# Macaron FFN, conv and RG-LRU hybrid mixer, FFN, final RMSNorm

A Trainium2 kernel in Tile, and a series of changes to it. Each change is traced through the code, then its result is given.

The kernel keeps the 512 tokens of the residual in four SBUF tiles `xt` and holds the normalised, transposed activations as a rounded part `h_hi` and a remainder `h_lo`. The dense weights arrive as slabs on the sync queue, are split the same way into `hl`, and each of their products is three matmuls per contraction tile, accumulated in PSUM. `run` walks a list `u` of units, each a function, mostly of matmuls, with a slab and an evacuation where it has them, and between matmuls and evacuation it advances generators in `chains` and `convs` that hold the norms before the mixer and the second FFN, the 31-tap convolution, the layernorm and the recurrence. Tiles made by `const` sit in pool `cp`, slabs in `wp`, and the other SBUF tiles in `sp`, mostly under shared tags such as `act`, `gbc` and `sg`. Semaphores come from the tracked reads and writes of the tiles, and a tile whose tag has no free slot waits until an earlier tile has had its last access.

## The reference

~~~python
import jax, jax.numpy as jnp
from jax import lax
import numpy as np
D_MODEL = 1024
BATCH = 1
SEQ = 512
DEPTH = 1
D_MIX = D_MODEL
W_CONV = D_MIX // 2
W_LRU = D_MIX - W_CONV
N_CONV_GROUPS = 8
N_LRU_HEADS = 8
LRU_HEAD_DIM = W_LRU // N_LRU_HEADS
CONV_WIDTH = 31
LRU_CONV_WIDTH = 4
LRU_C = 8.0
D_FF = 2816
FFN_RES_SCALE = 0.5
RMS_EPS = 1e-6
LN_EPS = 1e-5
kernel_name = "macaron_conformer_conv_rglru_hybrid"
def rmsnorm(x, g):
    xf = x.astype(jnp.float32)
    y = xf * lax.rsqrt(jnp.mean(xf * xf, axis=-1, keepdims=True) + RMS_EPS)
    return (y * g.astype(jnp.float32)).astype(x.dtype)
def layernorm(x, g, b):
    xf = x.astype(jnp.float32)
    mu = jnp.mean(xf, axis=-1, keepdims=True)
    xc = xf - mu
    var = jnp.mean(xc * xc, axis=-1, keepdims=True)
    y = xc * lax.rsqrt(var + LN_EPS)
    return (y * g.astype(jnp.float32) + b.astype(jnp.float32)).astype(x.dtype)
def swiglu_ffn(x, w_gate, w_up, w_down):
    return (jax.nn.silu(x @ w_gate) * (x @ w_up)) @ w_down
def causal_depthwise_conv(x, w, b):
    k = w.shape[0]
    c = x.shape[-1]
    out = lax.conv_general_dilated(
        x, w[:, None, :].astype(x.dtype), window_strides=(1,), padding=[(k - 1, 0)],
        dimension_numbers=("NWC", "WIO", "NWC"), feature_group_count=c)
    return out + b.astype(x.dtype)
def block_diag_linear(x, w, b):
    bsz, s, _ = x.shape
    xh = x.reshape(bsz, s, N_LRU_HEADS, LRU_HEAD_DIM)
    y = jnp.einsum("bshi,hij->bshj", xh, w.astype(x.dtype))
    return y.reshape(bsz, s, W_LRU) + b.astype(x.dtype)
def rg_lru(x, w_a, b_a, w_x, b_x, lam):
    xf = x.astype(jnp.float32)
    r = jax.nn.sigmoid(block_diag_linear(x, w_a, b_a).astype(jnp.float32))
    i = jax.nn.sigmoid(block_diag_linear(x, w_x, b_x).astype(jnp.float32))
    log_a = -LRU_C * r * jax.nn.softplus(-lam.astype(jnp.float32))
    a = jnp.exp(log_a)
    mult = jnp.sqrt(-jnp.expm1(2.0 * log_a))
    bterm = mult * (i * xf)
    def combine(lhs, rhs):
        a1, b1 = lhs
        a2, b2 = rhs
        return a1 * a2, a2 * b1 + b2
    _, h = lax.associative_scan(combine, (a, bterm), axis=1)
    return h.astype(x.dtype)
def hybrid_mixer(h, w_in, conv_dw, conv_dw_bias, conv_ln_g, conv_ln_b,
                 lru_conv_w, lru_conv_b, lru_w_a, lru_b_a, lru_w_x, lru_b_x, lru_lambda, w_out):
    z = h @ w_in
    c_val, c_gate, r_x, r_gate = jnp.split(
        z, [W_CONV, 2 * W_CONV, 2 * W_CONV + W_LRU], axis=-1)
    u = c_val * jax.nn.sigmoid(c_gate)
    u = causal_depthwise_conv(u, conv_dw, conv_dw_bias)
    u = jax.nn.silu(layernorm(u, conv_ln_g, conv_ln_b))
    xr = causal_depthwise_conv(r_x, lru_conv_w, lru_conv_b)
    yr = rg_lru(xr, lru_w_a, lru_b_a, lru_w_x, lru_b_x, lru_lambda)
    yr = yr * jax.nn.gelu(r_gate, approximate=True)
    return jnp.concatenate([u, yr], axis=-1) @ w_out
def setup_inputs(seed: int = 0) -> dict:
    key = jax.random.key(seed)
    ks = jax.random.split(key, 32)
    f32 = jnp.float32
    nrm = lambda k, shape, scale: jax.random.normal(k, shape, f32) * scale
    gain = lambda k, n: 1.0 + 0.02 * jax.random.normal(k, (n,), f32)
    d_in = 2 * W_CONV + 2 * W_LRU
    u = jax.random.uniform(ks[20], (W_LRU,), f32, 0.9, 0.999)
    a0 = u ** (1.0 / LRU_C)
    lru_lambda = jnp.log(a0) - jnp.log1p(-a0)
    return {
        "x": jax.random.normal(ks[0], (BATCH, SEQ, D_MODEL), f32),
        "ffn1_norm": gain(ks[1], D_MODEL),
        "ffn1_w_gate": nrm(ks[2], (D_MODEL, D_FF), D_MODEL ** -0.5),
        "ffn1_w_up": nrm(ks[3], (D_MODEL, D_FF), D_MODEL ** -0.5),
        "ffn1_w_down": nrm(ks[4], (D_FF, D_MODEL), D_FF ** -0.5),
        "mix_norm": gain(ks[5], D_MODEL),
        "w_in": nrm(ks[6], (D_MODEL, d_in), D_MODEL ** -0.5),
        "conv_dw": nrm(ks[7], (CONV_WIDTH, W_CONV), CONV_WIDTH ** -0.5),
        "conv_dw_bias": nrm(ks[8], (W_CONV,), 0.02),
        "conv_ln_g": gain(ks[9], W_CONV),
        "conv_ln_b": nrm(ks[10], (W_CONV,), 0.02),
        "lru_conv_w": nrm(ks[11], (LRU_CONV_WIDTH, W_LRU), LRU_CONV_WIDTH ** -0.5),
        "lru_conv_b": nrm(ks[12], (W_LRU,), 0.02),
        "lru_w_a": nrm(ks[13], (N_LRU_HEADS, LRU_HEAD_DIM, LRU_HEAD_DIM), LRU_HEAD_DIM ** -0.5),
        "lru_b_a": nrm(ks[14], (W_LRU,), 0.02),
        "lru_w_x": nrm(ks[15], (N_LRU_HEADS, LRU_HEAD_DIM, LRU_HEAD_DIM), LRU_HEAD_DIM ** -0.5),
        "lru_b_x": nrm(ks[16], (W_LRU,), 0.02),
        "lru_lambda": lru_lambda,
        "w_out": nrm(ks[17], (D_MIX, D_MODEL), D_MIX ** -0.5),
        "ffn2_norm": gain(ks[18], D_MODEL),
        "ffn2_w_gate": nrm(ks[19], (D_MODEL, D_FF), D_MODEL ** -0.5),
        "ffn2_w_up": nrm(ks[21], (D_MODEL, D_FF), D_MODEL ** -0.5),
        "ffn2_w_down": nrm(ks[22], (D_FF, D_MODEL), D_FF ** -0.5),
        "final_norm": gain(ks[23], D_MODEL),
    }
def reference(x, ffn1_norm, ffn1_w_gate, ffn1_w_up, ffn1_w_down, mix_norm, w_in,
              conv_dw, conv_dw_bias, conv_ln_g, conv_ln_b, lru_conv_w, lru_conv_b,
              lru_w_a, lru_b_a, lru_w_x, lru_b_x, lru_lambda, w_out,
              ffn2_norm, ffn2_w_gate, ffn2_w_up, ffn2_w_down, final_norm):
    for _ in range(DEPTH):
        x = x + FFN_RES_SCALE * swiglu_ffn(rmsnorm(x, ffn1_norm), ffn1_w_gate, ffn1_w_up, ffn1_w_down)
        x = x + hybrid_mixer(rmsnorm(x, mix_norm), w_in, conv_dw, conv_dw_bias, conv_ln_g, conv_ln_b,
                             lru_conv_w, lru_conv_b, lru_w_a, lru_b_a, lru_w_x, lru_b_x,
                             lru_lambda, w_out)
        x = x + FFN_RES_SCALE * swiglu_ffn(rmsnorm(x, ffn2_norm), ffn2_w_gate, ffn2_w_up, ffn2_w_down)
    return rmsnorm(x, final_norm)
_drawn_inputs = setup_inputs
def setup_inputs(seed=0):
    import zlib
    import numpy as np
    out = dict(_drawn_inputs(seed))
    spreads = {}
    factors = {'ffn1_norm': 5.973,
     'mix_norm': 4.944,
     'conv_dw_bias': 30.064,
     'conv_ln_g': 50.944,
     'conv_ln_b': 56.488,
     'lru_b_a': 32.127,
     'lru_b_x': 23.253,
     'ffn2_norm': 8.0,
     'final_norm': 8.474,
     'lru_conv_b': 3.748}
    for name, (base, spread) in spreads.items():
        noise = np.random.default_rng([zlib.crc32(name.encode()), seed]).standard_normal(out[name].shape)
        drawn = base * np.exp(spread * noise) if base else spread * noise
        out[name] = __import__('jax').numpy.asarray(drawn.astype(out[name].dtype))
    for name, factor in factors.items():
        out[name] = (out[name] * factor).astype(out[name].dtype)
    return out
~~~

## The kernel

This version passes the check below.

~~~python
from contextlib import ExitStack
import concourse.bass as bass
import concourse.tile as tile
from concourse import mybir
from concourse.masks import make_identity
from concourse._compat import with_exitstack
F32 = mybir.dt.float32
F32R = mybir.dt.float32r
AF = mybir.ActivationFunctionType
ALU = mybir.AluOpType
P = 128
D = 1024
KT = 8
FF = 2816
FT = 22
T = 512
NA = 10
NB = FT - NA
NG = 7
NG2A = 10
ND = 5
HT = 256
RAW_BUFS = 3
HL_BUFS = 5
ACT_BUFS = 19
AHEAD = (5, 4, 3)
POOL_AHEAD = 4.0
DVE_AHEAD = 1.0
RMS_EPS = 1e-6
LN_EPS = 1e-5
(P_DW, P_DWB, P_LNG, P_LNB, P_LW, P_LCB, P_BA, P_BX, P_LAM, P_N) = (
    0, 31, 32, 33, 34, 38, 39, 40, 41, 42)
@with_exitstack
def layer_kernel(ctx: ExitStack, tc, x, gains, w_g1, w_u1, w_d1a, w_d1b, w_in,
                 chan, w_a, w_x, w_out, w_g2, w_u2, w_d2a, w_d2b, out):
    nc = tc.nc
    V, S, G, PE = nc.vector, nc.scalar, nc.gpsimd, nc.tensor
    cp = ctx.enter_context(tc.tile_pool(name="cp", bufs=1))
    wp = ctx.enter_context(tc.tile_pool(name="wp", bufs=4))
    sp = ctx.enter_context(tc.tile_pool(name="sp", bufs=2))
    pd = ctx.enter_context(tc.tile_pool(name="pd", bufs=4, space=bass.MemoryType.PSUM))
    pp = ctx.enter_context(tc.tile_pool(name="pp", bufs=4, space=bass.MemoryType.PSUM))
    uid = [0]
    def nm(s):
        uid[0] += 1
        return f"{s}_{uid[0]}"
    def const(shape, name, dt=F32):
        return cp.tile(shape, dt, name=name, tag=name)
    xt = [const([P, D], f"xt{t}") for t in range(4)]
    h_hi = const([P, KT, T], "h_hi", F32R)
    h_lo = const([P, KT, T], "h_lo", F32R)
    ident = const([P, P], "ident")
    ones = const([P, P], "ones")
    neghalf = const([P, 1], "neghalf")
    lneps = const([P, 1], "lneps")
    ch = const([P, 4, P_N], "ch")
    bd = const([P, 2, 4, P], "bd")
    nsp = const([P, 4], "nsp")
    psp = const([P, 4], "psp")
    ub = const([P, 4, 30 + T], "ub")
    rxb = const([P, 4, 3 + T], "rxb")
    hlast = const([P, 4], "hlast")
    for t in range(4):
        nc.sync.dma_start(xt[t], x[t * P:(t + 1) * P, :])
    def load_gain(i):
        g = sp.tile([P, D], F32, name=nm("gbc"), tag="gbc", bufs=1)
        nc.sync.dma_start(g, gains[i:i + 1, :].broadcast_to([P, D]))
        return g
    clock = {"pe": 0.0, "dve": 0.0, "pool": 0.0}
    chains, convs, done = [], [], {}
    def dve(us):
        clock["dve"] = max(clock["dve"], clock["pe"] - 3.0) + us
    def slab_load(st, src):
        st["raw"] = wp.tile([P, D], F32, name=nm("raw"), tag="raw", bufs=RAW_BUFS)
        nc.sync.dma_start(st["raw"], src)
    def slab_hi(st):
        st["hl"] = wp.tile([P, 2, D], F32R, name=nm("hl"), tag="hl", bufs=HL_BUFS)
        S.copy(st["hl"][:, 0, :], st["raw"])
    def slab_lo(st, shared):
        eng = V
        if shared:
            clock["pool"] = max(clock["pool"], clock["pe"])
            if clock["pool"] - clock["pe"] < POOL_AHEAD:
                eng = G
                clock["pool"] += 2.4
        if eng is V:
            dve(1.15)
        eng.tensor_sub(st["hl"][:, 1, :], st["raw"], st["hl"][:, 0, :].bitcast(F32))
    def step_chains():
        for c in list(chains):
            if next(c, None) is None:
                chains.remove(c)
    def step_convs():
        while convs and clock["dve"] < clock["pe"] + DVE_AHEAD:
            us = next(convs[0], None)
            if us is None:
                convs.pop(0)
            else:
                dve(us)
    def need(key):
        while key not in done:
            assert chains or convs, key
            clock["pe"] += 2.0
            step_chains()
            step_convs()
        return done[key]
    def run(units, held):
        order = [i for i, x in enumerate(units) if x[0] is not None]
        st = [dict() for _ in order]
        put = [0, 0, 0]
        nth = 0
        for i, (src, shared, us, mm, evac) in enumerate(units):
            for stage, ahead in ((0, AHEAD[0]), (1, AHEAD[1]), (2, AHEAD[2])):
                most = HL_BUFS if i < held else len(order)
                while put[stage] < min(nth + ahead + 1, most):
                    q = put[stage]
                    if stage == 0:
                        slab_load(st[q], units[order[q]][0])
                    elif stage == 1:
                        slab_hi(st[q])
                    else:
                        slab_lo(st[q], units[order[q]][1])
                    put[stage] += 1
            hl = None
            if src is not None:
                hl = st[nth]["hl"]
                nth += 1
            mm(hl)
            clock["pe"] += us
            if us:
                step_chains()
                step_convs()
            if evac is not None:
                evac()
    def mm_feat(ps, hl, t0, n):
        w = hl.rearrange("p s (k f) -> p s k f", k=KT)
        seq = [(0, h_hi), (0, h_lo), (1, h_hi)]
        for s, (a, h) in enumerate(seq):
            for k in range(KT):
                PE.matmul(ps, w[:, a, k, :], h[:, k, t0:t0 + n],
                          start=(s == 0 and k == 0), stop=(s == 2 and k == KT - 1))
    def side_tile(name):
        if "free" in done:
            return pd.tile([P, T], F32, name=nm(name), tag="pd")
        return pp.tile([P, T], F32, name=nm(name), tag="pg")
    def m4(name, dt=F32):
        return sp.tile([P, 4, HT], dt, name=nm(name), tag="act", bufs=ACT_BUFS)
    def norm_stats(t):
        xn = sp.tile([P, D], F32, name=nm("xn"), tag="act", bufs=ACT_BUFS)
        ss = sp.tile([P, 2], F32, name=nm("ss"), tag="ss", bufs=4)
        S.activation(xn, xt[t], AF.Square, scale=1.0 / 32.0, accum_out=ss[:, 0:1])
        G.tensor_scalar_add(ss[:, 0:1], ss[:, 0:1], RMS_EPS)
        G.tensor_tensor(out=ss[:, 1:2], in0=ss[:, 0:1], in1=neghalf, op=ALU.pow)
        return xn, ss
    def norm_scale(t, xs, g):
        xn, ss = xs
        V.scalar_tensor_tensor(out=xn, in0=xt[t], scalar=ss[:, 1:2], in1=g,
                               op0=ALU.mult, op1=ALU.mult)
        dve(1.2)
    def transposed(t, xs):
        pts = []
        for hf in range(2):
            pt = side_tile("ptr").rearrange("p (a b) -> p a b", a=4)
            for k in range(4):
                PE.transpose(pt[:, k, :], xs[0][:, (hf * 4 + k) * P:(hf * 4 + k + 1) * P], ident)
            dst = (slice(None), slice(hf * 4, hf * 4 + 4), slice(t * P, (t + 1) * P))
            S.copy(h_hi[dst], pt)
            pts.append((pt, dst))
        return pts
    def transposed_lo(pts):
        for pt, dst in pts:
            V.tensor_sub(h_lo[dst], pt, h_hi[dst].bitcast(F32))
            dve(0.66)
    def norm_chain(toks, g):
        xs = [norm_stats(t) for t in toks]
        yield 1
        for t, x_ in zip(toks, xs):
            norm_scale(t, x_, g)
        yield 1
        p0 = transposed(toks[0], xs[0])
        yield 1
        transposed_lo(p0)
        p1 = transposed(toks[1], xs[1])
        yield 1
        transposed_lo(p1)
    def ffn_units(acts, j, wg, wu, parts, shared=False):
        box = {}
        def gate(t0, n, hl):
            if hl is not None:
                box["g"] = hl
            pg = pp.tile([P, T], F32, name=nm("pgate"), tag="pg")
            mm_feat(pg[:, :n], box["g"], t0, n)
            box["pg"] = pg
        def gate_out(t0, n):
            pg = box["pg"]
            sg = sp.tile([P, T], F32, name=nm("sg"), tag="sg", bufs=2)
            S.activation(sg[:, :n], pg[:, :n], AF.Silu)
            box["s"] = sg
        def up(t0, n, hl):
            if hl is not None:
                box["u"] = hl
            pu = pp.tile([P, T], F32, name=nm("pup"), tag="pg")
            mm_feat(pu[:, :n], box["u"], t0, n)
            box["pu"] = pu
        def up_out(t0, n):
            pu = box["pu"]
            sg = box["s"]
            act = acts[j]
            V.tensor_mul(sg[:, :n], pu[:, :n], sg[:, :n])
            S.copy(act[:, 0, t0:t0 + n], sg[:, :n])
            V.tensor_sub(act[:, 1, t0:t0 + n], sg[:, :n], act[:, 0, t0:t0 + n].bitcast(F32))
            dve(0.8 if n == 256 else 1.3)
        out_ = []
        for i, (t0, n) in enumerate(parts):
            us = 5.12 * n / 512
            out_.append((wg[j] if i == 0 else None, shared, us,
                         lambda hl, t0=t0, n=n: gate(t0, n, hl),
                         lambda t0=t0, n=n: gate_out(t0, n)))
            out_.append((wu[j] if i == 0 else None, shared, us,
                         lambda hl, t0=t0, n=n: up(t0, n, hl),
                         lambda t0=t0, n=n: up_out(t0, n)))
        return out_
    def new_act(_=None):
        return sp.tile([P, 2, T], F32R, name=nm("act"), tag="act", bufs=ACT_BUFS)
    class Acts(dict):
        def __missing__(self, j):
            self[j] = new_act()
            return self[j]
    def mm_tok(ps, ahi, alo, whi, wlo, first, last):
        PE.matmul(ps, ahi, whi, start=first, stop=False)
        PE.matmul(ps, ahi, wlo, start=False, stop=False)
        PE.matmul(ps, alo, whi, start=False, stop=last)
    def add_res(t, oh, ps, scale):
        sl = xt[t][:, oh * 512:(oh + 1) * 512]
        V.scalar_tensor_tensor(out=sl, in0=ps, scalar=scale, in1=sl,
                               op0=ALU.mult, op1=ALU.add)
        dve(0.66)
    def pd_tile():
        return pd.tile([P, 512], F32, name=nm("pd"), tag="pd")
    def down_a_units(wd, acts):
        box = {}
        def unit(oh, kp, hl):
            if kp == 0:
                box["ps"] = [pd_tile() for _ in range(4)]
            ps = box["ps"]
            hv = hl.rearrange("p s (j d) -> p s j d", j=2)
            for j in range(2):
                k = 2 * kp + j
                for t in range(4):
                    ts_ = slice(t * P, (t + 1) * P)
                    mm_tok(ps[t], acts[k][:, 0, ts_], acts[k][:, 1, ts_],
                           hv[:, 0, j, :], hv[:, 1, j, :], k == 0, k == NA - 1)
        def fin(oh):
            for t in range(4):
                add_res(t, oh, box["ps"][t], 0.5)
        return [(wd[oh, kp], False, 5.12, lambda hl, oh=oh, kp=kp: unit(oh, kp, hl),
                 (lambda oh=oh: fin(oh)) if kp == NA // 2 - 1 else None)
                for oh in range(2) for kp in range(NA // 2)]
    def pair_units(ws, n, left, toks, scale, shared, after):
        box = {}
        def unit(k, hl):
            if k == 0:
                done.pop("free", None)
                box["ps"] = [[pd_tile() for _ in range(2)] for _ in range(2)]
            ps = box["ps"]
            for i in range(2):
                hi, lo = left(k, i)
                for oh in range(2):
                    os_ = slice(oh * 512, (oh + 1) * 512)
                    mm_tok(ps[i][oh], hi, lo, hl[:, 0, os_], hl[:, 1, os_], k == 0, k == n - 1)
        def fin():
            for i, t in enumerate(toks):
                for oh in range(2):
                    add_res(t, oh, box["ps"][i][oh], scale)
            done["free"] = True
            after()
        return [(ws[k], shared, 2.56, lambda hl, k=k: unit(k, hl), fin if k == n - 1 else None)
                for k in range(n)]
    def down_b_units(wd, acts, toks, shared, after):
        def left(k, i):
            ts_ = slice(toks[i] * P, (toks[i] + 1) * P)
            return acts[k][:, 0, ts_], acts[k][:, 1, ts_]
        return pair_units(wd, NB, left, toks, 0.5, shared, after)
    def out_units(half, after):
        def left(c, i):
            hi, lo = need(f"y{half}" if c < 4 else f"u{half}{c - 4}")
            ts_ = slice(i * P, (i + 1) * P)
            return hi[:, c % 4, ts_], lo[:, c % 4, ts_]
        return pair_units([w_out[(c + 4) % 8] for c in range(8)], 8, left, (2 * half, 2 * half + 1), 1.0, True, after)
    def par(c, i):
        return ch[:, c, i:i + 1]
    def pz_tile(hl, half):
        pz = pp.tile([P, T], F32, name=nm("pz"), tag="pg")
        mm_feat(pz[:, :HT], hl, half * HT, HT)
        return pz[:, :HT]
    def zc_units(half):
        out_ = []
        for c in range(4):
            box = {}
            def gate(hl, box=box):
                box["pz"] = pz_tile(hl, half)
            def gate_out(box=box):
                box["s"] = sp.tile([P, T], F32, name=nm("sgc"), tag="sg", bufs=2)
                S.activation(box["s"][:, :HT], box["pz"], AF.Sigmoid)
            def val(hl, box=box):
                box["pv"] = pz_tile(hl, half)
            def val_out(c=c, box=box):
                o = 30 + half * HT
                V.tensor_mul(ub[:, c, o:o + HT], box["pv"], box["s"][:, :HT])
                dve(0.4)
                if c == 1:
                    convs.append(conv31(half))
                if c == 3:
                    done["zc" + str(half)] = True
            out_.append((w_in[4 + c], True, 2.56, gate, gate_out))
            out_.append((w_in[c], True, 2.56, val, val_out))
        return out_
    def rx_units(half):
        box = {}
        def unit(c, hl):
            if c == 0:
                box["xr"] = m4("xr")
            box["pz"] = pz_tile(hl, half)
        def unit_out(c):
            xr, pz = box["xr"], box["pz"]
            S.activation(xr[:, c, :], pz, AF.Identity, scale=par(c, P_LW + 3),
                         bias=par(c, P_LCB))
            S.copy(rxb[:, c, 3 + half * HT:3 + half * HT + HT], pz)
            for k in range(3):
                V.scalar_tensor_tensor(
                    out=xr[:, c, :], in0=rxb[:, c, half * HT + k:half * HT + k + HT],
                    scalar=par(c, P_LW + k), in1=xr[:, c, :], op0=ALU.mult, op1=ALU.add)
                dve(0.4)
            if c == 3:
                chains.append(lru(xr, half))
        return [(w_in[8 + c], True, 2.56, lambda hl, c=c: unit(c, hl), lambda c=c: unit_out(c)) for c in range(4)]
    def rg_units(half):
        def unit(c, hl):
            if c == 0:
                box["gl"] = m4("gl")
            box["pz"] = pz_tile(hl, half)
        def unit_out(c):
            pz = box["pz"]
            S.activation(box["gl"][:, c, :], pz, AF.Gelu_apprx_tanh)
            if c == 3:
                done["gl" + str(half)] = box["gl"]
        box = {}
        return [(w_in[12 + c], True, 2.56, lambda hl, c=c: unit(c, hl), lambda c=c: unit_out(c)) for c in range(4)]
    def conv31(half):
        cv = m4("cv")
        accs = [pp.tile([P, 2, HT], F32, name=nm("pc"), tag="pg") for _ in range(2)]
        for c2 in range(2):
            for j in range(31):
                for i in range(2):
                    c = 2 * c2 + i
                    acc = accs[i][:, c2, :]
                    src = ub[:, c, half * HT + j:half * HT + j + HT]
                    if j == 0:
                        V.tensor_scalar(out=acc, in0=src, scalar1=par(c, P_DW),
                                        scalar2=par(c, P_DWB), op0=ALU.mult, op1=ALU.add)
                    else:
                        V.scalar_tensor_tensor(out=cv[:, c, :] if j == 30 else acc,
                                               in0=src, scalar=par(c, P_DW + j),
                                               in1=acc, op0=ALU.mult, op1=ALU.add)
                    yield 0.4
        chains.append(layernorm(cv, half))
    def layernorm(cv, half):
        yield 1
        pmu = side_tile("pmu")
        for c in range(4):
            PE.matmul(pmu[:, :HT], ones, cv[:, c, :], start=(c == 0), stop=(c == 3))
        yield 1
        V.tensor_sub(cv, cv, pmu[:, None, :HT].broadcast_to([P, 4, HT]))
        dve(1.2)
        sq = m4("sq")
        S.activation(sq, cv, AF.Square)
        yield 1
        pvar = side_tile("pvar")
        for c in range(4):
            PE.matmul(pvar[:, :HT], ones, sq[:, c, :], start=(c == 0), stop=(c == 3))
        rs = sp.tile([P, T], F32, name=nm("rs"), tag="sg", bufs=2)
        S.activation(rs[:, :HT], pvar[:, :HT], AF.Sqrt, bias=lneps)
        yield 1
        V.reciprocal(rs[:, :HT], rs[:, :HT])
        V.tensor_mul(cv, cv, rs[:, None, :HT].broadcast_to([P, 4, HT]))
        dve(2.8)
        yield 1
        hi, lo = m4("uhi", F32R), m4("ulo", F32R)
        for c in range(4):
            S.activation(cv[:, c, :], cv[:, c, :], AF.Silu,
                         scale=par(c, P_LNG), bias=par(c, P_LNB))
            S.copy(hi[:, c, :], cv[:, c, :])
        yield 1
        for c in range(4):
            V.tensor_sub(lo[:, c, :], cv[:, c, :], hi[:, c, :].bitcast(F32))
            dve(0.4)
            done[f"u{half}{c}"] = (hi, lo)
            if c % 2:
                yield 1
    def lru(xr, half):
        r, i_ = m4("r"), m4("i")
        yield 1
        for c in range(4):
            pga = side_tile("pga").rearrange("p (a b) -> p a b", a=2)
            for gi in range(2):
                PE.matmul(pga[:, gi, :], bd[:, gi, c, :], xr[:, c, :], start=True, stop=True)
            S.activation(r[:, c, :], pga[:, 0, :], AF.Sigmoid, bias=par(c, P_BA))
            S.activation(i_[:, c, :], pga[:, 1, :], AF.Sigmoid, bias=par(c, P_BX))
            yield 1
        G.tensor_mul(xr, xr, i_)
        clock["pool"] += 2.4
        while "zc1" not in done:
            yield 1
        th = m4("th")
        for c in range(4):
            S.activation(th[:, c, :], r[:, c, :], AF.Tanh, scale=psp[:, c:c + 1])
            S.activation(r[:, c, :], r[:, c, :], AF.Exp, scale=nsp[:, c:c + 1])
            if c % 2:
                yield 1
        S.activation(i_, r, AF.Square)
        yield 1
        V.scalar_tensor_tensor(out=th, in0=i_, scalar=1.0, in1=th, op0=ALU.add, op1=ALU.mult)
        dve(1.2)
        yield 1
        S.activation(th, th, AF.Sqrt)
        yield 1
        G.tensor_mul(xr, xr, th)
        clock["pool"] += 2.4
        yield 1
        yield 1
        for c in range(4):
            V.tensor_tensor_scan(th[:, c, :], r[:, c, :], xr[:, c, :],
                                 0.0 if half == 0 else hlast[:, c:c + 1], ALU.mult, ALU.add)
            dve(0.4)
        if half == 0:
            V.tensor_copy(hlast, th[:, :, HT - 1])
        while "gl" + str(half) not in done:
            yield 1
        V.tensor_mul(th, th, done["gl" + str(half)])
        dve(1.15)
        hi, lo = m4("yhi", F32R), m4("ylo", F32R)
        S.copy(hi, th)
        yield 1
        V.tensor_sub(lo, th, hi.bitcast(F32))
        dve(1.15)
        done["y" + str(half)] = (hi, lo)
    def softplus_consts():
        lam = ch[:, :, P_LAM]
        tt = [sp.tile([P, 4], F32, name=nm("sc"), tag=f"sc{i}", bufs=1) for i in range(5)]
        na, e, s, s2, q = tt
        V.tensor_scalar_mul(na, lam, -1.0)
        V.tensor_max(e, lam, na)
        S.activation(e, e, AF.Exp, scale=-1.0)
        V.tensor_scalar_add(s, e, 2.0)
        V.reciprocal(s, s)
        V.tensor_mul(s, e, s)
        V.tensor_mul(s2, s, s)
        V.tensor_scalar_mul(q, s2, 1.0 / 21.0)
        for n in (19, 17, 15, 13, 11, 9, 7, 5, 3):
            V.scalar_tensor_tensor(out=q, in0=q, scalar=1.0 / n, in1=s2,
                                   op0=ALU.add, op1=ALU.mult)
        V.scalar_tensor_tensor(out=q, in0=q, scalar=1.0, in1=s, op0=ALU.add, op1=ALU.mult)
        V.tensor_scalar_max(na, na, 0.0)
        V.scalar_tensor_tensor(out=q, in0=q, scalar=2.0, in1=na, op0=ALU.mult, op1=ALU.add)
        V.tensor_scalar_mul(psp, q, 8.0)
        V.tensor_scalar_mul(nsp, q, -8.0)
    G.memset(neghalf, -0.5)
    make_identity(nc, ident)
    gains_of = {1: load_gain(0)}
    def mixer_params(_):
        G.memset(ones, 1.0 / 512.0)
        G.memset(lneps, LN_EPS)
        G.memset(bd, 0.0)
        G.memset(ub[:, :, 0:30], 0.0)
        G.memset(rxb[:, :, 0:3], 0.0)
        nc.sync.dma_start(ch, chan)
        for i, w in enumerate((w_a, w_x)):
            wv = w.rearrange("(c e) i j -> e i c j", e=2)
            nc.sync.dma_start(bd[0:64, i, :, 0:64], wv[0])
            nc.sync.dma_start(bd[64:128, i, :, 64:128], wv[1])
        softplus_consts()
        gains_of[2] = load_gain(1)
    def gain3(_):
        gains_of[3] = load_gain(2)
    def first_norm(toks):
        for _ in norm_chain(toks, gains_of[1]):
            pass
    def then(n, toks):
        return lambda: chains.append(norm_chain(toks, gains_of[n]))
    def do(fn):
        return [(None, False, 0.0, fn, None)]
    u = []
    a1, b1, a2, b2 = Acts(), Acts(), Acts(), Acts()
    A, B, ALL = (0, HT), (HT, HT), (0, T)
    early = [ffn_units(a1, j, w_g1, w_u1, [A, B]) for j in range(2)]
    u += early[0][:1] + do(lambda _: first_norm((2, 3))) + early[0][1:2] + early[1][:2]
    u += early[0][2:] + early[1][2:]
    n_early = len(u)
    for j in range(2, NA):
        u += ffn_units(a1, j, w_g1, w_u1, [ALL])
    u += down_a_units(w_d1a, a1)
    u += do(mixer_params)
    for j in range(NB):
        u += ffn_units(b1, j, w_g1[NA:], w_u1[NA:], [ALL])
    u += down_b_units(w_d1b, b1, (0, 1), False, then(2, (0, 1)))
    db = down_b_units(w_d1b, b1, (2, 3), True, then(2, (2, 3)))
    u += db[:ND] + zc_units(0) + db[ND:]
    u += do(gain3)
    u += rx_units(0) + zc_units(1) + rg_units(0) + rx_units(1)
    u += out_units(0, then(3, (0, 1))) + rg_units(1)
    for j in range(NG):
        u += ffn_units(a2, j, w_g2, w_u2, [A], True)
    u += out_units(1, then(3, (2, 3)))
    for j in range(NG, NG2A):
        u += ffn_units(a2, j, w_g2, w_u2, [A], True)
    for j in range(NG2A, NA):
        u += ffn_units(a2, j, w_g2, w_u2, [ALL])
    for j in range(NG2A):
        u += ffn_units(a2, j, w_g2, w_u2, [B])
    u += down_a_units(w_d2a, a2)
    for j in range(NB):
        u += ffn_units(b2, j, w_g2[NA:], w_u2[NA:], [ALL])
    last = {}
    def final(k, hl):
        if k == 0:
            last["ps"] = [[pd_tile(), pd_tile()] for _ in range(2)] + [
                [pp.tile([P, 512], F32, name=nm("pdl"), tag="pg") for _ in range(2)]
                for _ in range(2)]
            last["g"] = load_gain(3)
        last[k] = hl
        if k < NB - 4:
            for t in range(4):
                for oh in range(2):
                    final_mm(t, oh, k)
        elif k == NB - 1:
            for t in range(4):
                for oh in range(2):
                    for kk in range(NB - 4, NB):
                        final_mm(t, oh, kk)
            for t in range(4):
                for oh in range(2):
                    add_res(t, oh, last["ps"][t][oh], 0.5)
                xs = norm_stats(t)
                norm_scale(t, xs, last["g"])
                nc.sync.dma_start(out[t * P:(t + 1) * P, :], xs[0])
    def final_mm(t, oh, k):
        ts_, os_ = slice(t * P, (t + 1) * P), slice(oh * 512, (oh + 1) * 512)
        mm_tok(last["ps"][t][oh], b2[k][:, 0, ts_], b2[k][:, 1, ts_],
               last[k][:, 0, os_], last[k][:, 1, os_], k == 0, k == NB - 1)
    u += [(w_d2b[k], False, 5.12, lambda hl, k=k: final(k, hl), None) for k in range(NB)]
    first_norm((0, 1))
    run(u, n_early)
def kernel(**inputs):
    import numpy as np
    import concourse.bacc as bacc
    from concourse.bass_utils import run_bass_kernel_spmd
    f = {k: np.asarray(v) for k, v in inputs.items()}
    def feat_slabs(w):
        n = w.shape[1] // P
        return w.reshape(KT, P, n, P).transpose(2, 1, 0, 3).reshape(n, P, KT * P)
    def down_a(w):
        w = w[:NA * P].reshape(NA // 2, 2, P, 2, 512)
        return w.transpose(3, 0, 2, 1, 4).reshape(2, NA // 2, P, D)
    def down_b(w):
        return w[NA * P:].reshape(NB, P, D)
    rows = [f["conv_dw"]] + [f[k][None] for k in ("conv_dw_bias", "conv_ln_g", "conv_ln_b")]
    rows += [f["lru_conv_w"]]
    rows += [f[k][None] for k in ("lru_conv_b", "lru_b_a", "lru_b_x", "lru_lambda")]
    chan = np.concatenate(rows, axis=0).reshape(P_N, 4, P).transpose(2, 1, 0)
    arrays = {
        "x": f["x"].reshape(T, D),
        "gains": np.stack([f["ffn1_norm"], f["mix_norm"], f["ffn2_norm"], f["final_norm"]]),
        "w_g1": feat_slabs(f["ffn1_w_gate"]),
        "w_u1": feat_slabs(f["ffn1_w_up"]),
        "w_d1a": down_a(f["ffn1_w_down"]),
        "w_d1b": down_b(f["ffn1_w_down"]),
        "w_in": feat_slabs(f["w_in"]),
        "chan": chan,
        "w_a": f["lru_w_a"],
        "w_x": f["lru_w_x"],
        "w_out": f["w_out"].reshape(8, P, D),
        "w_g2": feat_slabs(f["ffn2_w_gate"]),
        "w_u2": feat_slabs(f["ffn2_w_up"]),
        "w_d2a": down_a(f["ffn2_w_down"]),
        "w_d2b": down_b(f["ffn2_w_down"]),
    }
    arrays = {"in_" + k: np.ascontiguousarray(v) for k, v in arrays.items()}
    nc = bacc.Bacc("TRN2", target_bir_lowering=False, num_devices=1)
    args = [nc.dram_tensor(k, a.shape, mybir.dt.from_np(a.dtype), kind="ExternalInput").ap()
            for k, a in arrays.items()]
    args.append(nc.dram_tensor("out_0", (T, D), F32, kind="ExternalOutput").ap())
    with tile.TileContext(nc) as tc:
        layer_kernel(tc, *args)
    r = run_bass_kernel_spmd(nc, [arrays], core_ids=[0])
    return r.results[0]["out_0"].reshape(1, T, D)
~~~

## The check

Each version is built for the chip and then run in the instruction-level simulator with its race detector on. The run must end, and the outputs must be finite and agree with the reference within bounds. A version can fail by a data race (a PSUM bank conflict among them), a semaphore race, a deadlock, NaN or inf, wrong values, a read of memory that it has not written, or a refusal by the build. The simulator fills memory that was never written with NaN and refuses most reads of bytes that still belong to an earlier tile. Tile gives a tile its slot at its first write; tiles of one tag take their slots in the order in which the code first writes them, while other ready work may be reordered; a deadlock over slots is found when the kernel is built.

## Change 1, to the kernel above

~~~diff
--- before.py
+++ after.py
@@ -60,8 +60,10 @@
     ub = const([P, 4, 30 + T], "ub")
     rxb = const([P, 4, 3 + T], "rxb")
     hlast = const([P, 4], "hlast")
-    for t in range(4):
-        nc.sync.dma_start(xt[t], x[t * P:(t + 1) * P, :])
+    nc.sync.dma_start(xt[0], x[0:P, :])
+    grow = const([1, D], "grow")
+    nc.sync.dma_start(grow, gains[0:1, :])
+    nc.sync.dma_start(xt[1], x[P:2 * P, :])
     def load_gain(i):
         g = sp.tile([P, D], F32, name=nm("gbc"), tag="gbc", bufs=1)
         nc.sync.dma_start(g, gains[i:i + 1, :].broadcast_to([P, D]))
@@ -157,6 +159,12 @@
         V.scalar_tensor_tensor(out=xn, in0=xt[t], scalar=ss[:, 1:2], in1=g,
                                op0=ALU.mult, op1=ALU.mult)
         dve(1.2)
+    def norm_scale_halves(t, xs, g):
+        xn, ss = xs
+        for oh in range(2):
+            sl = slice(oh * 512, (oh + 1) * 512)
+            V.scalar_tensor_tensor(out=xn[:, sl], in0=xt[t][:, sl], scalar=ss[:, 1:2],
+                                   in1=g[oh], op0=ALU.mult, op1=ALU.mult)
     def transposed(t, xs):
         pts = []
         for hf in range(2):
@@ -175,7 +183,10 @@
         xs = [norm_stats(t) for t in toks]
         yield 1
         for t, x_ in zip(toks, xs):
-            norm_scale(t, x_, g)
+            if isinstance(g, list):
+                norm_scale_halves(t, x_, g)
+            else:
+                norm_scale(t, x_, g)
         yield 1
         p0 = transposed(toks[0], xs[0])
         yield 1
@@ -364,20 +375,24 @@
                                                in1=acc, op0=ALU.mult, op1=ALU.add)
                     yield 0.4
         chains.append(layernorm(cv, half))
+    def channel_mean(v):
+        ps2 = sp.tile([P, 2, HT], F32, name=nm("ps2"), tag="sg", bufs=2)
+        V.tensor_add(ps2, v[:, 0:2, :], v[:, 2:4, :])
+        V.tensor_add(ps2[:, 0, :], ps2[:, 0, :], ps2[:, 1, :])
+        dve(1.1)
+        pm = side_tile("pm")
+        PE.matmul(pm[:, :HT], ones, ps2[:, 0, :], start=True, stop=True)
+        return pm
     def layernorm(cv, half):
         yield 1
-        pmu = side_tile("pmu")
-        for c in range(4):
-            PE.matmul(pmu[:, :HT], ones, cv[:, c, :], start=(c == 0), stop=(c == 3))
+        pmu = channel_mean(cv)
         yield 1
         V.tensor_sub(cv, cv, pmu[:, None, :HT].broadcast_to([P, 4, HT]))
         dve(1.2)
         sq = m4("sq")
         S.activation(sq, cv, AF.Square)
         yield 1
-        pvar = side_tile("pvar")
-        for c in range(4):
-            PE.matmul(pvar[:, :HT], ones, sq[:, c, :], start=(c == 0), stop=(c == 3))
+        pvar = channel_mean(sq)
         rs = sp.tile([P, T], F32, name=nm("rs"), tag="sg", bufs=2)
         S.activation(rs[:, :HT], pvar[:, :HT], AF.Sqrt, bias=lneps)
         yield 1
@@ -464,15 +479,20 @@
         V.scalar_tensor_tensor(out=q, in0=q, scalar=2.0, in1=na, op0=ALU.mult, op1=ALU.add)
         V.tensor_scalar_mul(psp, q, 8.0)
         V.tensor_scalar_mul(nsp, q, -8.0)
+    row1 = sp.tile([1, P], F32, name="row1", tag="sg", bufs=2)
+    V.memset(row1, 1.0)
+    g1ps = [pd_tile() for _ in range(2)]
+    for oh in range(2):
+        PE.matmul(g1ps[oh], row1, grow[:, oh * 512:(oh + 1) * 512], start=True, stop=True)
+    gains_of = {}
     G.memset(neghalf, -0.5)
     make_identity(nc, ident)
-    gains_of = {1: load_gain(0)}
+    G.memset(ones, 1.0 / 512.0)
+    G.memset(lneps, LN_EPS)
+    G.memset(bd, 0.0)
+    G.memset(ub[:, :, 0:30], 0.0)
+    G.memset(rxb[:, :, 0:3], 0.0)
     def mixer_params(_):
-        G.memset(ones, 1.0 / 512.0)
-        G.memset(lneps, LN_EPS)
-        G.memset(bd, 0.0)
-        G.memset(ub[:, :, 0:30], 0.0)
-        G.memset(rxb[:, :, 0:3], 0.0)
         nc.sync.dma_start(ch, chan)
         for i, w in enumerate((w_a, w_x)):
             wv = w.rearrange("(c e) i j -> e i c j", e=2)
@@ -483,7 +503,7 @@
     def gain3(_):
         gains_of[3] = load_gain(2)
     def first_norm(toks):
-        for _ in norm_chain(toks, gains_of[1]):
+        for _ in norm_chain(toks, g1ps):
             pass
     def then(n, toks):
         return lambda: chains.append(norm_chain(toks, gains_of[n]))
@@ -493,7 +513,11 @@
     a1, b1, a2, b2 = Acts(), Acts(), Acts(), Acts()
     A, B, ALL = (0, HT), (HT, HT), (0, T)
     early = [ffn_units(a1, j, w_g1, w_u1, [A, B]) for j in range(2)]
-    u += early[0][:1] + do(lambda _: first_norm((2, 3))) + early[0][1:2] + early[1][:2]
+    def rest_of_x(_):
+        for t in (2, 3):
+            nc.sync.dma_start(xt[t], x[t * P:(t + 1) * P, :])
+        first_norm((2, 3))
+    u += early[0][:1] + do(rest_of_x) + early[0][1:2] + early[1][:2]
     u += early[0][2:] + early[1][2:]
     n_early = len(u)
     for j in range(2, NA):
@@ -538,11 +562,23 @@
                     for kk in range(NB - 4, NB):
                         final_mm(t, oh, kk)
             for t in range(4):
-                for oh in range(2):
-                    add_res(t, oh, last["ps"][t][oh], 0.5)
-                xs = norm_stats(t)
-                norm_scale(t, xs, last["g"])
-                nc.sync.dma_start(out[t * P:(t + 1) * P, :], xs[0])
+                final_norm(t)
+    def final_norm(t):
+        xn = sp.tile([P, D], F32, name=nm("xo"), tag="act", bufs=ACT_BUFS)
+        ss = sp.tile([P, 4], F32, name=nm("sf"), tag="sf", bufs=4)
+        for oh in range(2):
+            sl = slice(oh * 512, (oh + 1) * 512)
+            add_res(t, oh, last["ps"][t][oh], 0.5)
+            S.activation(xn[:, sl], xt[t][:, sl], AF.Square, scale=1.0 / 32.0,
+                         accum_out=ss[:, oh:oh + 1])
+        G.tensor_scalar(out=ss[:, 2:3], in0=ss[:, 0:1], scalar1=ss[:, 1:2], scalar2=RMS_EPS,
+                        op0=ALU.add, op1=ALU.add)
+        G.tensor_tensor(out=ss[:, 3:4], in0=ss[:, 2:3], in1=neghalf, op=ALU.pow)
+        for oh in range(2):
+            sl = slice(oh * 512, (oh + 1) * 512)
+            V.scalar_tensor_tensor(out=xn[:, sl], in0=xt[t][:, sl], scalar=ss[:, 3:4],
+                                   in1=last["g"][:, sl], op0=ALU.mult, op1=ALU.mult)
+            nc.sync.dma_start(out[t * P:(t + 1) * P, sl], xn[:, sl])
     def final_mm(t, oh, k):
         ts_, os_ = slice(t * P, (t + 1) * P), slice(oh * 512, (oh + 1) * 512)
         mm_tok(last["ps"][t][oh], b2[k][:, 0, ts_], b2[k][:, 1, ts_],
~~~

The change broadcasts the first gain through PSUM from a one-row constant `grow`, defers the `xt[2]` and `xt[3]` loads to `rest_of_x`, pre-sums channels in `channel_mean`, hoists memsets and splits the final norm into halves. Two things are to be checked: whether all SBUF pools still fit a partition with `grow` in `cp`, and whether `ps2`, `rs` and the gate tiles can rotate through the two `sg` slots without deadlock.

`grow = const([1, D], "grow")` has one row, but a tile's bytes are reserved on every partition, so it costs 4096 there for the whole kernel. Rounded to 32 bytes, the other `cp` tiles take 49152 for `xt`, `h_hi` and `h_lo`, 8672 for `ub`, 8256 for `rxb`, 4096 for `bd` and 1856 for the rest: 76128 with `grow`. `wp` takes 3 × 4096 and 5 × 8192, together 53248. `sp` takes 19 × 4096 under `act`, 4096 under `gbc`, 2 × 2048 under `sg`, 4 × 32 each under `ss` and the new `sf`, and 5 × 32 for `softplus_consts`: 86432.

The Trainium skill's SBUF page gives 224 KiB less 16 KiB of descriptor scratch, 212992 bytes. After `cp` and `wp` at most 83616 remain, at least 2816 too few for `sp`.

`ps2` ends with the matmul in `channel_mean`, before `rs` is written, so one gate tile and one layernorm tile are the most open under `sg`. That rotation closes no circle, but `sp` cannot be placed and the build stops.

Verdict: the build refuses it.

Result: the version was refused by the build.

~~~text
ValueError: Not enough space for pool "sp" with 84.40625 kb per partition, max_allocated=0 in MemoryType.SB. There was 81.5 kb per partition left
  Pool allocated at kernel.py:40
  line 629, in kernel: layer_kernel(tc, *args)
~~~

## Change 2, to the kernel above

~~~diff
--- before.py
+++ after.py
@@ -60,8 +60,10 @@
     ub = const([P, 4, 30 + T], "ub")
     rxb = const([P, 4, 3 + T], "rxb")
     hlast = const([P, 4], "hlast")
-    for t in range(4):
-        nc.sync.dma_start(xt[t], x[t * P:(t + 1) * P, :])
+    nc.sync.dma_start(xt[0], x[0:P, :])
+    grow = sp.tile([1, D], F32, name="grow", tag="gbc", bufs=1)
+    nc.sync.dma_start(grow, gains[0:1, :])
+    nc.sync.dma_start(xt[1], x[P:2 * P, :])
     def load_gain(i):
         g = sp.tile([P, D], F32, name=nm("gbc"), tag="gbc", bufs=1)
         nc.sync.dma_start(g, gains[i:i + 1, :].broadcast_to([P, D]))
@@ -157,6 +159,12 @@
         V.scalar_tensor_tensor(out=xn, in0=xt[t], scalar=ss[:, 1:2], in1=g,
                                op0=ALU.mult, op1=ALU.mult)
         dve(1.2)
+    def norm_scale_halves(t, xs, g):
+        xn, ss = xs
+        for oh in range(2):
+            sl = slice(oh * 512, (oh + 1) * 512)
+            V.scalar_tensor_tensor(out=xn[:, sl], in0=xt[t][:, sl], scalar=ss[:, 1:2],
+                                   in1=g[oh], op0=ALU.mult, op1=ALU.mult)
     def transposed(t, xs):
         pts = []
         for hf in range(2):
@@ -175,7 +183,10 @@
         xs = [norm_stats(t) for t in toks]
         yield 1
         for t, x_ in zip(toks, xs):
-            norm_scale(t, x_, g)
+            if isinstance(g, list):
+                norm_scale_halves(t, x_, g)
+            else:
+                norm_scale(t, x_, g)
         yield 1
         p0 = transposed(toks[0], xs[0])
         yield 1
@@ -364,20 +375,24 @@
                                                in1=acc, op0=ALU.mult, op1=ALU.add)
                     yield 0.4
         chains.append(layernorm(cv, half))
+    def channel_mean(v):
+        ps2 = sp.tile([P, 2, HT], F32, name=nm("ps2"), tag="sg", bufs=2)
+        V.tensor_add(ps2, v[:, 0:2, :], v[:, 2:4, :])
+        V.tensor_add(ps2[:, 0, :], ps2[:, 0, :], ps2[:, 1, :])
+        dve(1.1)
+        pm = side_tile("pm")
+        PE.matmul(pm[:, :HT], ones, ps2[:, 0, :], start=True, stop=True)
+        return pm
     def layernorm(cv, half):
         yield 1
-        pmu = side_tile("pmu")
-        for c in range(4):
-            PE.matmul(pmu[:, :HT], ones, cv[:, c, :], start=(c == 0), stop=(c == 3))
+        pmu = channel_mean(cv)
         yield 1
         V.tensor_sub(cv, cv, pmu[:, None, :HT].broadcast_to([P, 4, HT]))
         dve(1.2)
         sq = m4("sq")
         S.activation(sq, cv, AF.Square)
         yield 1
-        pvar = side_tile("pvar")
-        for c in range(4):
-            PE.matmul(pvar[:, :HT], ones, sq[:, c, :], start=(c == 0), stop=(c == 3))
+        pvar = channel_mean(sq)
         rs = sp.tile([P, T], F32, name=nm("rs"), tag="sg", bufs=2)
         S.activation(rs[:, :HT], pvar[:, :HT], AF.Sqrt, bias=lneps)
         yield 1
@@ -464,15 +479,20 @@
         V.scalar_tensor_tensor(out=q, in0=q, scalar=2.0, in1=na, op0=ALU.mult, op1=ALU.add)
         V.tensor_scalar_mul(psp, q, 8.0)
         V.tensor_scalar_mul(nsp, q, -8.0)
+    row1 = sp.tile([1, P], F32, name="row1", tag="sg", bufs=2)
+    V.memset(row1, 1.0)
+    g1ps = [pd_tile() for _ in range(2)]
+    for oh in range(2):
+        PE.matmul(g1ps[oh], row1, grow[:, oh * 512:(oh + 1) * 512], start=True, stop=True)
+    gains_of = {}
     G.memset(neghalf, -0.5)
     make_identity(nc, ident)
-    gains_of = {1: load_gain(0)}
+    G.memset(ones, 1.0 / 512.0)
+    G.memset(lneps, LN_EPS)
+    G.memset(bd, 0.0)
+    G.memset(ub[:, :, 0:30], 0.0)
+    G.memset(rxb[:, :, 0:3], 0.0)
     def mixer_params(_):
-        G.memset(ones, 1.0 / 512.0)
-        G.memset(lneps, LN_EPS)
-        G.memset(bd, 0.0)
-        G.memset(ub[:, :, 0:30], 0.0)
-        G.memset(rxb[:, :, 0:3], 0.0)
         nc.sync.dma_start(ch, chan)
         for i, w in enumerate((w_a, w_x)):
             wv = w.rearrange("(c e) i j -> e i c j", e=2)
@@ -483,7 +503,7 @@
     def gain3(_):
         gains_of[3] = load_gain(2)
     def first_norm(toks):
-        for _ in norm_chain(toks, gains_of[1]):
+        for _ in norm_chain(toks, g1ps):
             pass
     def then(n, toks):
         return lambda: chains.append(norm_chain(toks, gains_of[n]))
@@ -538,11 +558,23 @@
                     for kk in range(NB - 4, NB):
                         final_mm(t, oh, kk)
             for t in range(4):
-                for oh in range(2):
-                    add_res(t, oh, last["ps"][t][oh], 0.5)
-                xs = norm_stats(t)
-                norm_scale(t, xs, last["g"])
-                nc.sync.dma_start(out[t * P:(t + 1) * P, :], xs[0])
+                final_norm(t)
+    def final_norm(t):
+        xn = sp.tile([P, D], F32, name=nm("xo"), tag="act", bufs=ACT_BUFS)
+        ss = sp.tile([P, 4], F32, name=nm("sf"), tag="sf", bufs=4)
+        for oh in range(2):
+            sl = slice(oh * 512, (oh + 1) * 512)
+            add_res(t, oh, last["ps"][t][oh], 0.5)
+            S.activation(xn[:, sl], xt[t][:, sl], AF.Square, scale=1.0 / 32.0,
+                         accum_out=ss[:, oh:oh + 1])
+        G.tensor_scalar(out=ss[:, 2:3], in0=ss[:, 0:1], scalar1=ss[:, 1:2], scalar2=RMS_EPS,
+                        op0=ALU.add, op1=ALU.add)
+        G.tensor_tensor(out=ss[:, 3:4], in0=ss[:, 2:3], in1=neghalf, op=ALU.pow)
+        for oh in range(2):
+            sl = slice(oh * 512, (oh + 1) * 512)
+            V.scalar_tensor_tensor(out=xn[:, sl], in0=xt[t][:, sl], scalar=ss[:, 3:4],
+                                   in1=last["g"][:, sl], op0=ALU.mult, op1=ALU.mult)
+            nc.sync.dma_start(out[t * P:(t + 1) * P, sl], xn[:, sl])
     def final_mm(t, oh, k):
         ts_, os_ = slice(t * P, (t + 1) * P), slice(oh * 512, (oh + 1) * 512)
         mm_tok(last["ps"][t][oh], b2[k][:, 0, ts_], b2[k][:, 1, ts_],
~~~

The change broadcasts the first gain through PSUM from a `grow` row under tag `gbc`, rewrites the startup loads of `x`, pre-sums channels in `channel_mean`, hoists memsets and splits the final norm into halves. Two things are to be checked: whether `ps2`, `rs` and the gate tiles can share the two `sg` slots without deadlock, and whether `xt[2]` and `xt[3]` are written before `first_norm((2, 3))` reads them.

`channel_mean` writes `ps2`, adds its halves in place and hands it to one matmul; nothing reads it afterwards. In `layernorm` the second `ps2` is therefore finished before `rs` is first written, and `rs` is read for the last time one step later, in `V.tensor_mul(cv, cv, rs[:, None, :HT].broadcast_to([P, 4, HT]))`. A gate tile lives from `gate_out` to the `up_out` or `val_out` of the next unit with matmuls, with one `step_chains()` between. At any line at most two `sg` tiles are open, and neither's readers need the tile that waits. Two slots suffice.

The loop that loaded all four `xt` tiles is gone, and the new lines load `xt[0]` and `xt[1]`. The second entry of `u` is `do(lambda _: first_norm((2, 3)))`, and its `norm_stats(2)` issues `S.activation(xn, xt[t], AF.Square, scale=1.0 / 32.0, accum_out=ss[:, 0:1])` over all 1024 columns of `xt[2]`. The first line that writes `xt[2]` is the `add_res` of `down_a_units`, later in `u`. The Scalar engine reads SBUF that nothing has written.

Verdict: it reads memory that it has not written, or goes out of bounds.

Result: the version read memory that it had not written, or went out of bounds.

~~~text
RuntimeError: Attempt to read data for sbuf tensor xt2_72 (id: 8) accessed memory that's uninitialized
~~~

## Change 3, to the kernel above

~~~diff
--- before.py
+++ after.py
@@ -493,7 +493,11 @@
     a1, b1, a2, b2 = Acts(), Acts(), Acts(), Acts()
     A, B, ALL = (0, HT), (HT, HT), (0, T)
     early = [ffn_units(a1, j, w_g1, w_u1, [A, B]) for j in range(2)]
-    u += early[0][:1] + do(lambda _: first_norm((2, 3))) + early[0][1:2] + early[1][:2]
+    def rest_of_x(_):
+        for t in (2, 3):
+            nc.sync.dma_start(xt[t], x[t * P:(t + 1) * P, :])
+        first_norm((2, 3))
+    u += early[0][:1] + do(rest_of_x) + early[0][1:2] + early[1][:2]
     u += early[0][2:] + early[1][2:]
     n_early = len(u)
     for j in range(2, NA):
~~~

The change replaces the lambda that runs `first_norm((2, 3))` with `rest_of_x`, which issues loads of `xt[2]` and `xt[3]` and then runs that norm, while the startup loop stays. Two things are to be checked: whether `norm_stats` reads `xt[2]` and `xt[3]` only after these loads have landed, and whether no `add_res` result in those tiles precedes the loads and is overwritten.

The startup loop issues one load for each of the four `xt` tiles. `rest_of_x` issues a second load of the same rows of `x` into `xt[2]` and `xt[3]`, and only then calls `first_norm((2, 3))`. The reads in `norm_stats` and `norm_scale` thus follow both loads in code, and the tracked dependencies put a wait for each load's completion before them and order the second write of a tile after the first. Both loads carry the same 128 rows, so the norm reads the rows of `x`.

`first_norm((0, 1))`, issued before `run`, reads no `xt` tile but `xt[0]` and `xt[1]`. `rest_of_x` is the second entry of `u`, after a single gate unit that reads `h_hi` and `h_lo`. `add_res` is the one function that writes `xt` from compute, and its first call is `fin` of `down_a_units`, placed after all ten `ffn_units` of `a1`. No residual sum exists when the reload is issued, and each later `add_res` into `xt[2]` or `xt[3]` waits for it. The list keeps its length, so `n_early` is still 9.

Verdict: it passes the check.

Result: the version passed the check.

## Change 4, on top of change 3

~~~diff
--- before.py
+++ after.py
@@ -60,8 +60,10 @@
     ub = const([P, 4, 30 + T], "ub")
     rxb = const([P, 4, 3 + T], "rxb")
     hlast = const([P, 4], "hlast")
-    for t in range(4):
-        nc.sync.dma_start(xt[t], x[t * P:(t + 1) * P, :])
+    nc.sync.dma_start(xt[0], x[0:P, :])
+    grow = sp.tile([1, D], F32, name="grow", tag="gbc", bufs=1)
+    nc.sync.dma_start(grow, gains[0:1, :])
+    nc.sync.dma_start(xt[1], x[P:2 * P, :])
     def load_gain(i):
         g = sp.tile([P, D], F32, name=nm("gbc"), tag="gbc", bufs=1)
         nc.sync.dma_start(g, gains[i:i + 1, :].broadcast_to([P, D]))
@@ -157,6 +159,12 @@
         V.scalar_tensor_tensor(out=xn, in0=xt[t], scalar=ss[:, 1:2], in1=g,
                                op0=ALU.mult, op1=ALU.mult)
         dve(1.2)
+    def norm_scale_halves(t, xs, g):
+        xn, ss = xs
+        for oh in range(2):
+            sl = slice(oh * 512, (oh + 1) * 512)
+            V.scalar_tensor_tensor(out=xn[:, sl], in0=xt[t][:, sl], scalar=ss[:, 1:2],
+                                   in1=g[oh], op0=ALU.mult, op1=ALU.mult)
     def transposed(t, xs):
         pts = []
         for hf in range(2):
@@ -175,7 +183,10 @@
         xs = [norm_stats(t) for t in toks]
         yield 1
         for t, x_ in zip(toks, xs):
-            norm_scale(t, x_, g)
+            if isinstance(g, list):
+                norm_scale_halves(t, x_, g)
+            else:
+                norm_scale(t, x_, g)
         yield 1
         p0 = transposed(toks[0], xs[0])
         yield 1
@@ -364,20 +375,24 @@
                                                in1=acc, op0=ALU.mult, op1=ALU.add)
                     yield 0.4
         chains.append(layernorm(cv, half))
+    def channel_mean(v):
+        ps2 = sp.tile([P, 2, HT], F32, name=nm("ps2"), tag="sg", bufs=2)
+        V.tensor_add(ps2, v[:, 0:2, :], v[:, 2:4, :])
+        V.tensor_add(ps2[:, 0, :], ps2[:, 0, :], ps2[:, 1, :])
+        dve(1.1)
+        pm = side_tile("pm")
+        PE.matmul(pm[:, :HT], ones, ps2[:, 0, :], start=True, stop=True)
+        return pm
     def layernorm(cv, half):
         yield 1
-        pmu = side_tile("pmu")
-        for c in range(4):
-            PE.matmul(pmu[:, :HT], ones, cv[:, c, :], start=(c == 0), stop=(c == 3))
+        pmu = channel_mean(cv)
         yield 1
         V.tensor_sub(cv, cv, pmu[:, None, :HT].broadcast_to([P, 4, HT]))
         dve(1.2)
         sq = m4("sq")
         S.activation(sq, cv, AF.Square)
         yield 1
-        pvar = side_tile("pvar")
-        for c in range(4):
-            PE.matmul(pvar[:, :HT], ones, sq[:, c, :], start=(c == 0), stop=(c == 3))
+        pvar = channel_mean(sq)
         rs = sp.tile([P, T], F32, name=nm("rs"), tag="sg", bufs=2)
         S.activation(rs[:, :HT], pvar[:, :HT], AF.Sqrt, bias=lneps)
         yield 1
@@ -464,15 +479,20 @@
         V.scalar_tensor_tensor(out=q, in0=q, scalar=2.0, in1=na, op0=ALU.mult, op1=ALU.add)
         V.tensor_scalar_mul(psp, q, 8.0)
         V.tensor_scalar_mul(nsp, q, -8.0)
+    row1 = sp.tile([1, P], F32, name="row1", tag="sg", bufs=2)
+    V.memset(row1, 1.0)
+    g1ps = [pd_tile() for _ in range(2)]
+    for oh in range(2):
+        PE.matmul(g1ps[oh], row1, grow[:, oh * 512:(oh + 1) * 512], start=True, stop=True)
+    gains_of = {}
     G.memset(neghalf, -0.5)
     make_identity(nc, ident)
-    gains_of = {1: load_gain(0)}
+    G.memset(ones, 1.0 / 512.0)
+    G.memset(lneps, LN_EPS)
+    G.memset(bd, 0.0)
+    G.memset(ub[:, :, 0:30], 0.0)
+    G.memset(rxb[:, :, 0:3], 0.0)
     def mixer_params(_):
-        G.memset(ones, 1.0 / 512.0)
-        G.memset(lneps, LN_EPS)
-        G.memset(bd, 0.0)
-        G.memset(ub[:, :, 0:30], 0.0)
-        G.memset(rxb[:, :, 0:3], 0.0)
         nc.sync.dma_start(ch, chan)
         for i, w in enumerate((w_a, w_x)):
             wv = w.rearrange("(c e) i j -> e i c j", e=2)
@@ -483,7 +503,7 @@
     def gain3(_):
         gains_of[3] = load_gain(2)
     def first_norm(toks):
-        for _ in norm_chain(toks, gains_of[1]):
+        for _ in norm_chain(toks, g1ps):
             pass
     def then(n, toks):
         return lambda: chains.append(norm_chain(toks, gains_of[n]))
@@ -542,11 +562,23 @@
                     for kk in range(NB - 4, NB):
                         final_mm(t, oh, kk)
             for t in range(4):
-                for oh in range(2):
-                    add_res(t, oh, last["ps"][t][oh], 0.5)
-                xs = norm_stats(t)
-                norm_scale(t, xs, last["g"])
-                nc.sync.dma_start(out[t * P:(t + 1) * P, :], xs[0])
+                final_norm(t)
+    def final_norm(t):
+        xn = sp.tile([P, D], F32, name=nm("xo"), tag="act", bufs=ACT_BUFS)
+        ss = sp.tile([P, 4], F32, name=nm("sf"), tag="sf", bufs=4)
+        for oh in range(2):
+            sl = slice(oh * 512, (oh + 1) * 512)
+            add_res(t, oh, last["ps"][t][oh], 0.5)
+            S.activation(xn[:, sl], xt[t][:, sl], AF.Square, scale=1.0 / 32.0,
+                         accum_out=ss[:, oh:oh + 1])
+        G.tensor_scalar(out=ss[:, 2:3], in0=ss[:, 0:1], scalar1=ss[:, 1:2], scalar2=RMS_EPS,
+                        op0=ALU.add, op1=ALU.add)
+        G.tensor_tensor(out=ss[:, 3:4], in0=ss[:, 2:3], in1=neghalf, op=ALU.pow)
+        for oh in range(2):
+            sl = slice(oh * 512, (oh + 1) * 512)
+            V.scalar_tensor_tensor(out=xn[:, sl], in0=xt[t][:, sl], scalar=ss[:, 3:4],
+                                   in1=last["g"][:, sl], op0=ALU.mult, op1=ALU.mult)
+            nc.sync.dma_start(out[t * P:(t + 1) * P, sl], xn[:, sl])
     def final_mm(t, oh, k):
         ts_, os_ = slice(t * P, (t + 1) * P), slice(oh * 512, (oh + 1) * 512)
         mm_tok(last["ps"][t][oh], b2[k][:, 0, ts_], b2[k][:, 1, ts_],
~~~

The change broadcasts the first gain through PSUM from a `grow` row under tag `gbc`, leaves the `xt[2]` and `xt[3]` loads to `rest_of_x`, pre-sums channels in `channel_mean`, hoists memsets and halves the final norm. Two things are to be checked: whether `grow` gives up the single `gbc` slot before `load_gain(1)` needs it, and whether `ps2`, `rs` and the gate tiles rotate through two `sg` slots without deadlock.

`grow` is written by the load of `gains[0:1, :]` and read by two matmuls, `PE.matmul(g1ps[oh], row1, grow[:, oh * 512:(oh + 1) * 512], start=True, stop=True)`, issued before `run`. They need that load, the memset of `row1` and two `pd` slots that nothing has used yet. The norms read the copies in `g1ps`, two of the four `pd` tiles, and `first_norm((2, 3))` is through with them before `down_a_units` asks for four. `load_gain(1)` comes later, in `mixer_params`, and its load waits for two matmuls that do not depend on it. The `gbc` slot is given up.

`row1` leaves `sg` with the same two matmuls. Each `ps2` is written, summed in place and read by one matmul within one step, before `rs` is first written. `rs` stays open across one `yield`. A gate tile is open from `gate_out` to the `up_out` or `val_out` of the next unit with matmuls. So one gate tile and one of `ps2` and `rs` are open at most, two tiles for two slots, and the readers of neither wait for the other. Every first write gets its slot.

Verdict: it passes the check.

Result: the version passed the check.

## Change 5, to the kernel above

~~~diff
--- before.py
+++ after.py
@@ -60,8 +60,10 @@
     ub = const([P, 4, 30 + T], "ub")
     rxb = const([P, 4, 3 + T], "rxb")
     hlast = const([P, 4], "hlast")
-    for t in range(4):
-        nc.sync.dma_start(xt[t], x[t * P:(t + 1) * P, :])
+    nc.sync.dma_start(xt[0], x[0:P, :])
+    grow = const([1, D], "grow")
+    nc.sync.dma_start(grow, gains[0:1, :])
+    nc.sync.dma_start(xt[1], x[P:2 * P, :])
     def load_gain(i):
         g = sp.tile([P, D], F32, name=nm("gbc"), tag="gbc", bufs=1)
         nc.sync.dma_start(g, gains[i:i + 1, :].broadcast_to([P, D]))
~~~

The change replaces the startup loop over `xt` with loads of `xt[0]` and `xt[1]`, and between them loads the first gain row into a new constant `grow`. Two things are to be checked: whether `xt[2]` and `xt[3]` are written before `first_norm((2, 3))` reads them, and whether all SBUF pools still fit a partition with `grow` in `cp`.

The removed loop loaded four `xt` tiles; the new lines load `xt[0]` and `xt[1]`. The second entry of `u`, `first_norm((2, 3))`, reads `xt[2]` and `xt[3]` in `norm_stats`, before any `add_res` writes them. That is a read of unwritten memory, but it is met only when instructions run, after the pools have been placed.

`grow = const([1, D], "grow")` reserves 4096 bytes on every partition although it has one row. Rounded to 32 bytes, `cp` holds 49152 for `xt`, `h_hi` and `h_lo`, 8672 for `ub`, 8256 for `rxb`, 4096 for `bd`, 1856 of small tiles and this 4096: 76128. `wp` holds 3 × 4096 and 5 × 8192: 53248. `sp` asks for 19 × 4096 under `act`, 4096 under `gbc`, 2 × 2048 under `sg`, 4 × 32 under `ss` and 5 × 32 for `softplus_consts`: 86304. The Trainium skill's SBUF page leaves 208 KiB, 212992 bytes, after descriptor scratch. `cp` and `wp` leave at most 83616 of it, at least 2688 too few, so the build refuses `sp`.

Verdict: the build refuses it.

Result: the version was refused by the build.

~~~text
ValueError: Not enough space for pool "sp" with 84.28125 kb per partition, max_allocated=0 in MemoryType.SB. There was 81.5 kb per partition left
  Pool allocated at kernel.py:40
  line 595, in kernel: layer_kernel(tc, *args)
~~~

## Change 6, to the kernel above

~~~diff
--- before.py
+++ after.py
@@ -60,8 +60,10 @@
     ub = const([P, 4, 30 + T], "ub")
     rxb = const([P, 4, 3 + T], "rxb")
     hlast = const([P, 4], "hlast")
-    for t in range(4):
-        nc.sync.dma_start(xt[t], x[t * P:(t + 1) * P, :])
+    nc.sync.dma_start(xt[0], x[0:P, :])
+    grow = sp.tile([1, D], F32, name="grow", tag="gbc", bufs=1)
+    nc.sync.dma_start(grow, gains[0:1, :])
+    nc.sync.dma_start(xt[1], x[P:2 * P, :])
     def load_gain(i):
         g = sp.tile([P, D], F32, name=nm("gbc"), tag="gbc", bufs=1)
         nc.sync.dma_start(g, gains[i:i + 1, :].broadcast_to([P, D]))
~~~

The change replaces the startup loop over `xt` with loads of `xt[0]` and `xt[1]`, and between them loads the first gain row into `grow`, a one-row tile under tag `gbc`. Two things are to be checked: whether `grow` frees the single `gbc` slot for the tile of `load_gain(0)`, and whether every `xt` tile that `norm_stats` reads, `xt[2]` and `xt[3]` included, has been written.

`grow` is a `[1, D]` tile of 4096 bytes under tag `gbc` with `bufs=1`, the size of the gain tile that `load_gain` requests there. Its one access is its own load, `nc.sync.dma_start(grow, gains[0:1, :])`; no line reads it. The tile is therefore released when that load completes, and that load depends on nothing issued later. The broadcast load in `load_gain(0)` waits for that and then takes the slot. This place holds.

`norm_chain` starts with `xs = [norm_stats(t) for t in toks]`. For `first_norm((0, 1))` the tiles are `xt[0]` and `xt[1]`, and both have loads. The second entry of `u` calls `first_norm((2, 3))`, so `norm_stats(2)` issues `S.activation(xn, xt[t], AF.Square, scale=1.0 / 32.0, accum_out=ss[:, 0:1])` on `xt[2]`. The loop that loaded `xt[2]` and `xt[3]` has been removed, and the first other write to them is `add_res` in `down_a_units`, much later in `u`. The square reads 1024 columns that no instruction has written, and the version fails at that read.

Verdict: it reads memory that it has not written, or goes out of bounds.

Result: the version read memory that it had not written, or went out of bounds.

~~~text
RuntimeError: Attempt to read data for sbuf tensor xt2_72 (id: 8) accessed memory that's uninitialized
~~~

## Change 7, on top of change 4

~~~diff
--- before.py
+++ after.py
@@ -61,7 +61,7 @@
     rxb = const([P, 4, 3 + T], "rxb")
     hlast = const([P, 4], "hlast")
     nc.sync.dma_start(xt[0], x[0:P, :])
-    grow = sp.tile([1, D], F32, name="grow", tag="gbc", bufs=1)
+    grow = const([1, D], "grow")
     nc.sync.dma_start(grow, gains[0:1, :])
     nc.sync.dma_start(xt[1], x[P:2 * P, :])
     def load_gain(i):
@@ -479,7 +479,7 @@
         V.scalar_tensor_tensor(out=q, in0=q, scalar=2.0, in1=na, op0=ALU.mult, op1=ALU.add)
         V.tensor_scalar_mul(psp, q, 8.0)
         V.tensor_scalar_mul(nsp, q, -8.0)
-    row1 = sp.tile([1, P], F32, name="row1", tag="sg", bufs=2)
+    row1 = const([1, P], "row1")
     V.memset(row1, 1.0)
     g1ps = [pd_tile() for _ in range(2)]
     for oh in range(2):
~~~

The change moves `grow` from tag `gbc` and `row1` from tag `sg` into constants of their own in pool `cp`. Two things are to be checked: whether the matmuls into `g1ps` read `row1` and `grow` only after the memset and the load have written them, and whether all SBUF pools together still fit a partition with both constants allocated for the whole kernel.

`V.memset(row1, 1.0)` and the load `nc.sync.dma_start(grow, gains[0:1, :])` both stand in code before the two matmuls into `g1ps`. The tracked dependencies make each matmul wait for the Vector engine's write and for the load's completion, whichever pool holds the tiles. The order holds.

A constant in `cp` has its own tag and one slot, and a one-row tile reserves its bytes on every partition: 4096 for `grow`, 512 for `row1`. The other `cp` tiles, rounded to 32 bytes, come to 72032, so `cp` is 76640. `wp` takes 3 × 4096 and 5 × 8192, 53248. `sp` does not shrink, because `gbc` is still sized by the `[P, D]` gains and `sg` by 2048-byte tiles: 19 × 4096 + 4096 + 2 × 2048 + 128 + 128 for `ss` and `sf` + 160 for `softplus_consts` = 86432. The Trainium skill's SBUF page leaves 208 KiB, 212992 bytes, beside the descriptor scratch. Of these at most 83104 remain for `sp`, at least 3328 too few, and the build refuses the pool.

Verdict: the build refuses it.

Result: the version was refused by the build.

~~~text
ValueError: Not enough space for pool "sp" with 84.40625 kb per partition, max_allocated=0 in MemoryType.SB. There was 81 kb per partition left
  Pool allocated at kernel.py:40
  line 629, in kernel: layer_kernel(tc, *args)
~~~
